# RG-LRU gate projections as paired 64-row matmuls over compact weights, with partition-half DMAs to reassemble the gates

A Trainium2 kernel in Tile, reviewed for correctness before it was run.

## The reference

~~~python
import math
import jax, jax.numpy as jnp
from jax import lax
import numpy as np
D_MODEL = 1024
BATCH = 1
SEQ = 256
DEPTH = 1
DEC_BATCH = 1
DEC_SEQ = 1024
PAST_LEN = 128
N_MIXERS = 2
GRID_W = 64
N_HEADS = 16
HEAD_DIM = D_MODEL // N_HEADS
WIN_ROWS = 8
WIN_COLS = 16
D_RNN = D_MODEL
N_BLOCKS = 16
BLOCK = D_RNN // N_BLOCKS
CONV_W = 4
CONV_LEFT = 2
LRU_C = 8.0
D_FF = 4 * D_MODEL
EPS = 1e-6
kernel_name = "hybrid_rglru_natten_encoder"
def rms_norm(x, g):
    xf = x.astype(jnp.float32)
    y = xf * lax.rsqrt(jnp.mean(xf * xf, axis=-1, keepdims=True) + EPS)
    return (y * g.astype(jnp.float32)).astype(x.dtype)
def centred_dwconv(x, w, b):
    S = x.shape[1]
    xp = jnp.pad(x, ((0, 0), (CONV_LEFT, CONV_W - 1 - CONV_LEFT), (0, 0)))
    y = b
    for k in range(CONV_W):
        y = y + xp[:, k:k + S] * w[k]
    return y
def block_diag_linear(x, w, b):
    B, S, _ = x.shape
    xb = x.reshape(B, S, N_BLOCKS, BLOCK)
    y = jnp.einsum('bsni,nij->bsnj', xb, w) + b
    return y.reshape(B, S, D_RNN)
def _lin_combine(left, right):
    a1, b1 = left
    a2, b2 = right
    return (a1 * a2, a2 * b1 + b2)
def rglru_direction(x, wa, ba, wx, bx, lam, reverse):
    r = jax.nn.sigmoid(block_diag_linear(x, wa, ba).astype(jnp.float32))
    i = jax.nn.sigmoid(block_diag_linear(x, wx, bx).astype(jnp.float32))
    log_a = LRU_C * r * jax.nn.log_sigmoid(lam.astype(jnp.float32))
    a = jnp.exp(log_a)
    mult = jnp.sqrt(-jnp.expm1(2.0 * log_a))
    b = mult * i * x.astype(jnp.float32)
    _, h = lax.associative_scan(_lin_combine, (a, b), axis=1, reverse=reverse)
    return h
def rglru_mixer(x, w_in, conv_w, conv_b,
                fwd_wa, fwd_ba, fwd_wx, fwd_bx, fwd_lam,
                bwd_wa, bwd_ba, bwd_wx, bwd_bx, bwd_lam, w_out):
    u = x @ w_in
    xr, gate = u[..., :D_RNN], u[..., D_RNN:]
    xr = centred_dwconv(xr, conv_w, conv_b)
    h = (rglru_direction(xr, fwd_wa, fwd_ba, fwd_wx, fwd_bx, fwd_lam, False)
         + rglru_direction(xr, bwd_wa, bwd_ba, bwd_wx, bwd_bx, bwd_lam, True))
    return (h.astype(x.dtype) * jax.nn.gelu(gate)) @ w_out
def na_mixer(x, w_qkv, rpb, w_o):
    B, S, D = x.shape
    rows = S // GRID_W
    kh = min(WIN_ROWS, rows)
    qkv = (x @ w_qkv).reshape(B, rows, GRID_W, 3, N_HEADS, HEAD_DIM)
    q = qkv[:, :, :, 0] * (HEAD_DIM ** -0.5)
    k = qkv[:, :, :, 1]
    v = qkv[:, :, :, 2]
    cols = np.arange(GRID_W)
    cs = np.clip(cols - WIN_COLS // 2, 0, GRID_W - WIN_COLS)
    col_idx = cs[:, None] + np.arange(WIN_COLS)[None, :]
    col_off = col_idx - cols[:, None]
    rpb_col = rpb[:, :, col_off + WIN_COLS - 1]
    def row_step(args):
        r, q_r = args
        rs = jnp.clip(r - kh // 2, 0, rows - kh)
        k_nb = lax.dynamic_slice_in_dim(k, rs, kh, axis=1)[:, :, col_idx]
        v_nb = lax.dynamic_slice_in_dim(v, rs, kh, axis=1)[:, :, col_idx]
        s = jnp.einsum('bchd,bicjhd->bhcij', q_r, k_nb).astype(jnp.float32)
        row_off = rs + jnp.arange(kh) - r
        bias = rpb_col[:, row_off + WIN_ROWS - 1]
        s = s + jnp.transpose(bias, (0, 2, 1, 3)).astype(jnp.float32)[None]
        p = jax.nn.softmax(s.reshape(B, N_HEADS, GRID_W, kh * WIN_COLS), axis=-1)
        p = p.reshape(B, N_HEADS, GRID_W, kh, WIN_COLS).astype(v.dtype)
        return jnp.einsum('bhcij,bicjhd->bchd', p, v_nb)
    o = lax.map(row_step, (jnp.arange(rows), jnp.moveaxis(q, 1, 0)))
    o = jnp.moveaxis(o, 0, 1).reshape(B, S, D)
    return o @ w_o
def sq_relu_mlp(x, w_up, w_down):
    h = jax.nn.relu(x @ w_up)
    return (h * h) @ w_down
def setup_inputs(seed: int = 0) -> dict:
    key = jax.random.key(seed)
    ks = iter(jax.random.split(key, 40))
    def nrm(shape, scale):
        return jax.random.normal(next(ks), shape, jnp.float32) * scale
    def gain(n):
        return 1.0 + 0.02 * jax.random.normal(next(ks), (n,), jnp.float32)
    def lam():
        a0 = jax.random.uniform(next(ks), (D_RNN,), jnp.float32, minval=0.9, maxval=0.999)
        return jnp.log(a0) - jnp.log1p(-a0)
    d = {}
    d['x_prompt'] = nrm((BATCH, SEQ, D_MODEL), 1.0)
    d['x_sample'] = nrm((DEC_BATCH, DEC_SEQ, D_MODEL), 1.0)
    d['l0_norm_mix'] = gain(D_MODEL)
    d['l0_w_in'] = nrm((D_MODEL, 2 * D_RNN), D_MODEL ** -0.5)
    d['l0_conv_w'] = nrm((CONV_W, D_RNN), CONV_W ** -0.5)
    d['l0_conv_b'] = nrm((D_RNN,), 0.01)
    for dirn in ('fwd', 'bwd'):
        d['l0_%s_wa' % dirn] = nrm((N_BLOCKS, BLOCK, BLOCK), BLOCK ** -0.5)
        d['l0_%s_ba' % dirn] = nrm((N_BLOCKS, BLOCK), 0.01)
        d['l0_%s_wx' % dirn] = nrm((N_BLOCKS, BLOCK, BLOCK), BLOCK ** -0.5)
        d['l0_%s_bx' % dirn] = nrm((N_BLOCKS, BLOCK), 0.01)
        d['l0_%s_lam' % dirn] = lam()
    d['l0_w_out'] = nrm((D_RNN, D_MODEL), D_RNN ** -0.5)
    d['l0_norm_ffn'] = gain(D_MODEL)
    d['l0_w_up'] = nrm((D_MODEL, D_FF), D_MODEL ** -0.5)
    d['l0_w_down'] = nrm((D_FF, D_MODEL), D_FF ** -0.5)
    d['l1_norm_mix'] = gain(D_MODEL)
    d['l1_w_qkv'] = nrm((D_MODEL, 3 * D_MODEL), D_MODEL ** -0.5)
    d['l1_rpb'] = nrm((N_HEADS, 2 * WIN_ROWS - 1, 2 * WIN_COLS - 1), 0.1)
    d['l1_w_o'] = nrm((D_MODEL, D_MODEL), D_MODEL ** -0.5)
    d['l1_norm_ffn'] = gain(D_MODEL)
    d['l1_w_up'] = nrm((D_MODEL, D_FF), D_MODEL ** -0.5)
    d['l1_w_down'] = nrm((D_FF, D_MODEL), D_FF ** -0.5)
    d['final_norm'] = gain(D_MODEL)
    return d
def reference(x_prompt, x_sample,
              l0_norm_mix, l0_w_in, l0_conv_w, l0_conv_b,
              l0_fwd_wa, l0_fwd_ba, l0_fwd_wx, l0_fwd_bx, l0_fwd_lam,
              l0_bwd_wa, l0_bwd_ba, l0_bwd_wx, l0_bwd_bx, l0_bwd_lam,
              l0_w_out, l0_norm_ffn, l0_w_up, l0_w_down,
              l1_norm_mix, l1_w_qkv, l1_rpb, l1_w_o, l1_norm_ffn, l1_w_up, l1_w_down,
              final_norm):
    def mix0(h):
        return rglru_mixer(h, l0_w_in, l0_conv_w, l0_conv_b,
                           l0_fwd_wa, l0_fwd_ba, l0_fwd_wx, l0_fwd_bx, l0_fwd_lam,
                           l0_bwd_wa, l0_bwd_ba, l0_bwd_wx, l0_bwd_bx, l0_bwd_lam, l0_w_out)
    def mix1(h):
        return na_mixer(h, l1_w_qkv, l1_rpb, l1_w_o)
    layers = [
        (mix0, l0_norm_mix, l0_norm_ffn, l0_w_up, l0_w_down),
        (mix1, l1_norm_mix, l1_norm_ffn, l1_w_up, l1_w_down),
    ]
    def trunk(x):
        for i in range(DEPTH):
            mix, g_mix, g_ffn, w_up, w_down = layers[i]
            x = x + mix(rms_norm(x, g_mix))
            x = x + sq_relu_mlp(rms_norm(x, g_ffn), w_up, w_down)
        return rms_norm(x, final_norm)
    y_prompt = trunk(x_prompt)
    y_sample = trunk(x_sample)
    return (y_prompt, y_sample)
_drawn_inputs = setup_inputs
def setup_inputs(seed=0):
    import zlib
    import numpy as np
    out = dict(_drawn_inputs(seed))
    spreads = {}
    factors = {'l0_norm_mix': 3.525,
     'l0_fwd_ba': 42.576,
     'l0_fwd_bx': 37.929,
     'l0_bwd_ba': 45.784,
     'l0_bwd_bx': 36.786,
     'l0_norm_ffn': 9.797,
     'final_norm': 9.496,
     'l0_conv_b': 4.171}
    for name, (base, spread) in spreads.items():
        noise = np.random.default_rng([zlib.crc32(name.encode()), seed]).standard_normal(out[name].shape)
        drawn = base * np.exp(spread * noise) if base else spread * noise
        out[name] = __import__('jax').numpy.asarray(drawn.astype(out[name].dtype))
    for name, factor in factors.items():
        out[name] = (out[name] * factor).astype(out[name].dtype)
    return out
~~~

## The kernel before

This version passed the check below.

Parts that the change does not touch are left out, as marked.

~~~python
from contextlib import ExitStack
import concourse.bass as bass
import concourse.tile as tile
from concourse import mybir
from concourse._compat import with_exitstack
from concourse.masks import make_identity
F32 = mybir.dt.float32
F32R = mybir.dt.float32r
AF = mybir.ActivationFunctionType
ALU = mybir.AluOpType
P = 128
D = 1024
KD = D // P
NS = 1024
NP = 256
FF = 4096
MF = FF // P
EPS = 1e-6
CHUNKS = ((0, 512), (512, 512), (1024, 256))
V_G1, V_CW, V_CB, V_GB, V_LAM, V_G2, V_GF, NV = 0, 8, 40, 48, 80, 96, 104, 112
@with_exitstack
def kernel_body(
    ctx: ExitStack,
    tc: tile.TileContext,
    xT: bass.AP,
    vec: bass.AP,
    w_in: bass.AP,
    w_gate: bass.AP,
    w_out: bass.AP,
    w_up: bass.AP,
    w_down: bass.AP,
    y_out: bass.AP,
):
    nc = tc.nc
    V, A, T, SP, G = nc.vector, nc.scalar, nc.tensor, nc.sync, nc.gpsimd
    perm = ctx.enter_context(tc.tile_pool(name="perm", bufs=1))
    slots = ctx.enter_context(tc.tile_pool(name="slots", bufs=1))
    dram = ctx.enter_context(tc.tile_pool(name="dram", bufs=1, space=bass.MemoryType.DRAM))
    early = ExitStack()
    small = [early.enter_context(tc.tile_pool(name="small", bufs=1))]
    psum = ctx.enter_context(tc.tile_pool(name="psum", bufs=8, space=bass.MemoryType.PSUM))
    def s4(shape, dt, name):
        return slots.tile(shape, dt, tag="s4", bufs=49, name=name)
    def s1(shape, dt, name):
        return small[0].tile(shape, dt, tag="s1", bufs=22 if small[0].name == "small" else 4, name=name)
    def ps():
        return psum.tile([P, 512], F32, tag="ps", name="ps")
    ident = perm.tile([P, P], F32, tag="ident", name="ident")
    ones = perm.tile([P, P], F32, tag="ones", name="ones")
    onesr = perm.tile([P, P], F32R, tag="onesr", name="onesr")
    colh = perm.tile([P, 6], F32R, tag="colh", name="colh")
    coll = perm.tile([P, 6], F32R, tag="coll", name="coll")
    vt = perm.tile([P, NV], F32, tag="vt", name="vt")
    eps = perm.tile([P, 1], F32, tag="eps", name="eps")
    sm = perm.tile([P, 32], F32, tag="sm", name="sm")
    cd = sm[:, 0:16]
    cdh = sm[:, 16:32]
    tmp = perm.tile([P, 64], F32, tag="tmp", name="tmp")
    ltmp = perm.tile([P, 64], F32, tag="ltmp", name="ltmp")
    def split_tiles(i):
        n = CHUNKS[i][1]
        kk = 1024 // n
        out = []
        for w in "hl":
            ts = [s4([P, kk, n], F32R, f"x{w}{i}_{j}") for j in range(KD // kk)]
            out.append([ts[k // kk][:, k % kk] for k in range(KD)])
        return out
    def f32(ap):
        return ap.bitcast(F32)
    def mm3(out, wh, wl, xh, xl, first=True, last=True, more=False):
        T.matmul(out, wh, xh, start=first, stop=False, skip_group_check=more)
        T.matmul(out, wh, xl, start=False, stop=False, skip_group_check=more)
        T.matmul(out, wl, xh, start=False, stop=last, skip_group_check=more)
    def proj(out, w, x):
        for k in range(KD):
            mm3(out, w[0][:, k], w[1][:, k], x[0][k], x[1][k], k == 0, k == KD - 1)
    WS = [P, KD, P]
    def w_load(src, name, shape=WS):
        raw = s4(shape, F32, name)
        SP.dma_start(out=raw, in_=src)
        return raw
    def w_hi(raw, name):
        h = s4(list(raw.shape), F32R, name)
        A.activation(h, raw, AF.Copy)
        return h
    def w_lo(raw, h, name, eng=None):
        l = s4(list(raw.shape), F32R, name)
        (eng or V).tensor_tensor(l, raw, f32(h), ALU.subtract)
        return l
    def w_split(raw, name, eng=None):
        h = w_hi(raw, name + "h")
        return h, w_lo(raw, h, name + "l", eng)
    def col_sum(src, n, pt=None):
        pt = ps() if pt is None else pt
        for j in range(n // P):
            T.matmul(pt[:, j:j + 1], src[:, j * P:(j + 1) * P], ones[:, 0:1], start=True, stop=True)
        return pt[:, :n // P]
    def rsqrt_cols(dst, tm, pt):
        A.activation(dst, pt, AF.Sqrt, scale=1.0 / D, bias=eps)
        V.reciprocal(dst, dst)
        V.scalar_tensor_tensor(out=tm, in0=dst, scalar=-0.5 / D, in1=dst, op0=ALU.mult, op1=ALU.mult)
        V.scalar_tensor_tensor(out=tm, in0=pt, scalar=EPS * D, in1=tm, op0=ALU.add, op1=ALU.mult)
        V.scalar_tensor_tensor(out=dst, in0=tm, scalar=1.5, in1=dst, op0=ALU.add, op1=ALU.mult)
    def col_split(col):
        nt = col.shape[1]
        ch, cl = colh[:, :nt], coll[:, :nt]
        V.tensor_copy(ch, col)
        V.tensor_tensor(cl, col, f32(ch), ALU.subtract)
        return ch, cl
    def diag(col, n):
        return diag_of(*col_split(col))
    def diag_of(ch, cl):
        nt = ch.shape[1]
        dg = s4([P, 2, nt, P], F32R, "dg")
        for j, c in enumerate((ch, cl)):
            V.tensor_tensor(dg[:, j], ident[:, None, :].to_broadcast([P, nt, P]),
                            f32(c)[:, :, None].to_broadcast([P, nt, P]), ALU.mult)
        return dg
    def expand(dg, pt=None):
        pt = ps()[:, :dg.shape[2] * P] if pt is None else pt
        for j in range(2):
            T.matmul(pt, onesr, dg[:, j].rearrange("p t j -> p (t j)"), start=j == 0, stop=j == 1)
        return pt
    raws = {}
    R = {}
    def load_x(i, js, step=None):
        o, n = CHUNKS[i]
        kk = 1024 // n
        for j in js:
            r = s4([P, kk, n], F32, f"xr{i}_{j}")
            for q in range(0, kk, step or kk):
                ks = slice(j * kk + q, j * kk + q + (step or kk))
                SP.dma_start(out=r[:, q:q + (step or kk)], in_=xT[:, ks, o:o + n])
            raws[i, j] = r
    def split_x(i, ks=range(KD)):
        o, n = CHUNKS[i]
        kk = 1024 // n
        if i not in xhl:
            xhl[i] = split_tiles(i)
        xh, xl = xhl[i]
        for k in ks:
            src = raws[i, k // kk][:, k % kk]
            g = vt[:, V_G1 + k:V_G1 + k + 1]
            A.activation(xh[k], src, AF.Copy, scale=g)
            V.scalar_tensor_tensor(out=xl[k], in0=src, scalar=g, in1=f32(xh[k]), op0=ALU.mult, op1=ALU.subtract)
    def square_x(i, js=None):
        o, n = CHUNKS[i]
        kk = 1024 // n
        for j in range(KD // kk) if js is None else js:
            A.activation(raws[i, j], raws[i, j], AF.Square)
    def sum_x_head(i):
        for j in (1, 2):
            V.tensor_tensor(raws[i, 0], raws[i, 0], raws.pop((i, j)), ALU.add)
    def sum_x(i):
        kk = 1024 // CHUNKS[i][1]
        rs = [raws.pop((i, j)) for j in range(KD // kk) if (i, j) in raws]
        for r in rs[1:]:
            V.tensor_tensor(rs[0], rs[0], r, ALU.add)
# ... lines 159 to 163 left out
    def cols(i):
        o, n = CHUNKS[i]
        return slice(o // P, (o + n) // P)
    def R_cols(c, pt):
        dst, tm = tmp[:, 16 + c.start:16 + c.stop], tmp[:, 32 + c.start:32 + c.stop]
        rsqrt_cols(dst, tm, pt)
        return col_split(dst)
    def R_rows(i, dg, pt):
        A.activation(R[i], expand(dg, pt), AF.Copy)
    BOTH = (0, 1)
    xr, cc, chl, gwt, graw, ri, at = {}, {}, {}, [], {}, {}, {}
    WX, WG, WO, Y = {}, {}, {}, {}
    pX, pG = {}, {}
    def pair(name, dt=F32):
        return s4([P, NS], dt, name + "s"), s1([P, NP], dt, name + "p")
    def x_proj(m, i):
        pt = ps()
        proj(pt[:, :CHUNKS[i][1]], WX[m], xhl[i])
        pX[m, i] = pt
    def g_proj(m, i):
        pt = ps()
        proj(pt[:, :CHUNKS[i][1]], WG[m], xhl[i])
        pG[m, i] = pt
    def x_alloc(m):
        xr[m] = pair(f"xr{m}")
    def x_evac(m, i):
        o, n = CHUNKS[i]
        dst = xr[m][0][:, o:o + n] if i < 2 else xr[m][1]
        V.tensor_tensor(dst, pX.pop((m, i))[:, :n], R[i], ALU.mult)
    def conv0(m, parts=BOTH, eng=None):
        if m not in cc:
            cc[m] = pair(f"c{m}")
        for p in parts:
            cx, xx, n = cc[m][p], xr[m][p], (NS, NP)[p]
            col = V_CW + 16 + m
            if eng is V:
                V.tensor_scalar(out=cx, in0=xx, scalar1=vt[:, col:col + 1], scalar2=vt[:, V_CB + m:V_CB + m + 1],
                                op0=ALU.mult, op1=ALU.add)
            else:
                A.activation(cx, xx, AF.Identity, scale=vt[:, col:col + 1], bias=vt[:, V_CB + m:V_CB + m + 1])
    def conv_taps(m, parts=BOTH):
        for p in parts:
            cx, xx, n = cc[m][p], xr[m][p], (NS, NP)[p]
            for k in (0, 1, 3):
                col = V_CW + 8 * k + m
                a, b = max(0, 2 - k), n - max(0, k - 2)
                V.scalar_tensor_tensor(out=cx[:, a:b], in0=xx[:, a + k - 2:b + k - 2], scalar=vt[:, col:col + 1], in1=cx[:, a:b],
                                       op0=ALU.mult, op1=ALU.add)
    def c_hi(m, parts=BOTH):
        if m not in chl:
            chl[m] = [pair(f"ch{m}", F32R), pair(f"cl{m}", F32R)]
        for p in parts:
            A.activation(chl[m][0][p], cc[m][p], AF.Copy)
    def c_lo(m, parts=BOTH):
        for p in parts:
            V.tensor_tensor(chl[m][1][p], cc[m][p], f32(chl[m][0][p]), ALU.subtract)
    def gate_load(m):
        graw[m] = s1([P, 4, 64], F32, f"gr{m}")
        SP.dma_start(out=graw[m], in_=w_gate[m])
    def gate_hi(m):
        g = gwt[m % 2]
        for rows in (slice(0, 64), slice(64, 128)):
            A.activation(g[rows, 0, :, rows], graw[m][rows], AF.Copy)
    def gate_lo(m):
        g = gwt[m % 2]
        r = graw.pop(m)
        for rows in (slice(0, 64), slice(64, 128)):
            V.tensor_tensor(g[rows, 1, :, rows], r[rows], f32(g[rows, 0, :, rows]), ALU.subtract)
    def gates(m, order):
        g = gwt[m % 2]
        h, l = chl[m]
        if m not in ri:
            ri[m] = [None] * 4
        for q, i in order:
            if ri[m][q] is None:
                ri[m][q] = pair(f"g{m}_{q}")
            t = ri[m][q]
            bcol = V_GB + 8 * q + m
            o, n = CHUNKS[i]
            pt = ps()
            ch, cl = (h[0][:, o:o + n], l[0][:, o:o + n]) if i < 2 else (h[1], l[1])
            mm3(pt[:, :n], g[:, 0, q], g[:, 1, q], ch, cl)
            dst = t[0][:, o:o + n] if i < 2 else t[1]
            A.activation(dst, pt[:, :n], AF.Sigmoid, bias=vt[:, bcol:bcol + 1])
    def ix(m, d, parts=BOTH):
        for p in parts:
            it = ri[m][2 * d + 1][p]
            V.tensor_tensor(it, it, cc[m][p], ALU.mult)
    def decay(m, d, parts=BOTH):
        if (m, d) not in at:
            at[m, d] = pair(f"a{m}_{d}")
        col = 8 * d + m
        for p in parts:
            ax, rx = at[m, d][p], ri[m][2 * d][p]
            A.activation(ax, rx, AF.Exp, scale=cd[:, col:col + 1])
            A.activation(rx, rx, AF.Tanh, scale=cdh[:, col:col + 1])
    def roots(m, d, parts=BOTH):
        for p in parts:
            rx = ri[m][2 * d][p]
            A.activation(rx, rx, AF.Sqrt)
    def scan(m, d, parts=BOTH):
        for p in parts:
            ax, rx, bx = at[m, d][p], ri[m][2 * d][p], ri[m][2 * d + 1][p]
            V.scalar_tensor_tensor(out=rx, in0=ax, scalar=1.0, in1=rx, op0=ALU.add, op1=ALU.mult)
            V.tensor_tensor(bx, bx, rx, ALU.mult)
            if d == 0:
                V.tensor_tensor_scan(rx, ax, bx, 0.0, ALU.mult, ALU.add)
            else:
                V.tensor_tensor_scan(rx[:, ::-1], ax[:, ::-1], bx[:, ::-1], 0.0, ALU.mult, ALU.add)
    def h_sum(m, parts=BOTH):
        for p in parts:
            V.tensor_tensor(ri[m][0][p], ri[m][0][p], ri[m][2][p], ALU.add)
    def g_evac(m, i):
        o, n = CHUNKS[i]
        if m not in Y:
            Y[m] = pair(f"Y{m}")
        V.tensor_tensor(yx(i, m), pG.pop((m, i))[:, :n], R[i], ALU.mult)
    def gelu(m, parts=BOTH):
        for p in parts:
            A.activation(Y[m][p], Y[m][p], AF.Gelu_apprx_tanh)
    def y_mul(m, parts=BOTH):
        for p in parts:
            V.tensor_tensor(Y[m][p], Y[m][p], ri[m][0][p], ALU.mult)
    def wx_load(m):
        raws["X", m] = w_load(w_in[m], f"wX{m}")
    def wg_load(m):
        raws["G", m] = w_load(w_in[KD + m], f"wG{m}")
    def wx_hi(m):
        WX[m] = [w_hi(raws["X", m], f"wX{m}h")]
    def wx_lo(m, eng=None):
        WX[m].append(w_lo(raws.pop(("X", m)), WX[m][0], f"wX{m}l", eng))
    def wg_hi(m):
        WG[m] = [w_hi(raws["G", m], f"wG{m}h")]
    def wg_lo(m, eng=None):
        WG[m].append(w_lo(raws.pop(("G", m)), WG[m][0], f"wG{m}l", eng))
    def yx(i, k):
        o, n = CHUNKS[i]
        return Y[k][0][:, o:o + n] if i < 2 else Y[k][1]
    yhl, sqa, xres = {}, {}, {}
    def y_hi(i, k, hi=None):
# ... lines 304 to 306 left out
        elif k % 2 == 0:
            yhl["t"] = s4([P, 4, n], F32R, f"yhl{i}_{k}")
            t = yhl["t"][:, 0:2]
        else:
            t = yhl["t"][:, 2:4]
        if hi is V:
            V.tensor_copy(t[:, 0], yx(i, k))
        else:
            A.activation(t[:, 0], yx(i, k), AF.Copy)
        yhl[i, k] = t
    def y_lo(i, k):
        t = yhl[i, k]
        V.tensor_tensor(t[:, 1], yx(i, k), f32(t[:, 0]), ALU.subtract)
    def y_split(i, k, hi=None):
        y_hi(i, k, hi)
# ... lines 322 to 324 left out
    def wo_split(m, hi=None):
        raw = raws.pop(("O", m))
        if hi is V:
            h = s4(WS, F32R, f"wo{m}h")
            V.tensor_copy(h, raw)
            WO[m] = h, w_lo(raw, h, f"wo{m}l")
        else:
            WO[m] = w_split(raw, f"wo{m}")
    def xres_load(i, j):
        o, n = CHUNKS[i]
        kk = 1024 // n
        r = s4([P, kk, n], F32, f"xres{i}_{j}")
        SP.dma_start(out=r, in_=xT[:, j * kk:(j + 1) * kk, o:o + n])
        for q in range(kk):
            xres[i, j * kk + q] = r[:, q]
    pO = {}
    def o_mm(i, m, ks):
        if (i, m) not in pO:
            pO[i, m] = ps()
        pt = pO[i, m][:, :CHUNKS[i][1]]
        wh, wl = WO[m]
        for k in ks:
            t = yhl[i, k]
            mm3(pt, wh[:, k], wl[:, k], t[:, 0], t[:, 1], k == 0, k == KD - 1)
    def o_evac(i, m):
        V.tensor_tensor(yx(i, m), pO.pop((i, m))[:, :CHUNKS[i][1]], xres.pop((i, m)), ALU.add)
    def x1_sq(i, m):
        sq_add(i, m, yx(i, m))
    def sq_add(i, m, src, eng=None):
        n = CHUNKS[i][1]
        if m == 0:
            sqa[i] = s4([P, 512], F32, f"sqa{i}")
            A.activation(sqa[i][:, :n], src, AF.Square)
        else:
            sq = s4([P, 512], F32, f"sq{i}_{m}")
            A.activation(sq[:, :n], src, AF.Square)
            (eng or V).tensor_tensor(sqa[i][:, :n], sqa[i][:, :n], sq[:, :n], ALU.add)
    vcol = {}
    def norm_cols(i, pt):
        c = cols(i)
        dst, tm = tmp[:, 16 + c.start:16 + c.stop], tmp[:, 32 + c.start:32 + c.stop]
        rsqrt_cols(dst, tm, pt)
        return dst
    def sq_cols(i):
        n = CHUNKS[i][1]
        vcol[i] = diag(norm_cols(i, col_sum(sqa.pop(i), n)), n)
    def x1_rows(i):
        vcol[i] = expand(vcol[i])
    WU, XO, hid = {}, {}, {}
    hb = []
    PARTS = ("B11", "B21", "B22", "T1", "T2", "T3", "T4")
    def xo_alloc(name):
        hl = [[s4([P, 2, 512], F32R, f"xo{name}{w}{j}") for j in range(2)] for w in "hl"]
        XO[name] = [[ts[k // 2][:, k % 2] for k in range(4)] for ts in hl]
    def xo_hi(name, k, src):
        A.activation(XO[name][0][k], src, AF.Copy)
    def xo_lo(name, k, src):
        V.tensor_tensor(XO[name][1][k], src, f32(XO[name][0][k]), ALU.subtract)
    def x1_spill(i, m):
        xd[i, m] = dram.tile([P, CHUNKS[i][1]], F32, name=f"xd{i}_{m}")
        SP.dma_start(out=xd[i, m], in_=yx(i, m))
    def x1_scale(i, m):
        a = yx(i, m)
        V.scalar_tensor_tensor(out=a, in0=a, scalar=vt[:, V_G2 + m:V_G2 + m + 1], in1=vcol[i], op0=ALU.mult, op1=ALU.mult)
    def x1_norm(i, ms):
        for m in ms:
            x1_scale(i, m)
            if i == 2:
                A.activation(x1hl[2][0][m], yx(2, m), AF.Copy)
            else:
                xo_hi(("B11", "B21")[m // 4], m % 4, yx(i, m))
        for m in ms:
            if i == 2:
                V.tensor_tensor(x1hl[2][1][m], yx(2, m), f32(x1hl[2][0][m]), ALU.subtract)
            else:
                xo_lo(("B11", "B21")[m // 4], m % 4, yx(i, m))
    def up_load(t):
        raws["U", t] = w_load(w_up[t], f"wu{t}")
    def up_sums(j, eng=G, ws=(0, 1)):
        r0, r1 = raws.pop(("V", j), None) or (raws["U", 2 * j], raws["U", 2 * j + 1])
        if 1 not in ws:
            raws["V", j] = r0, r1
        for w in ws:
            raws["S", j, w] = s4([P, 2, 4, P], F32, f"wus{w}{j}")
        sa, sb = (raws.get(("S", j, w)) for w in range(2))
        if 0 in ws:
            eng.tensor_tensor(sa[:, 0], r1[:, 0:4], r1[:, 4:8], ALU.add)
            eng.tensor_tensor(sa[:, 1], sa[:, 0], r0[:, 0:4], ALU.subtract)
        if 1 in ws:
            eng.tensor_tensor(sb[:, 0], r0[:, 0:4], r1[:, 0:4], ALU.subtract)
            eng.tensor_tensor(sb[:, 1], r0[:, 4:8], sa[:, 1], ALU.subtract)
    def row_split(t, lo=None):
        WU["R", t] = w_split(raws.pop(("U", t)), f"wu{t}", lo)
    def sum_split(j, w, lo=None):
        WU["S", j, w] = w_split(raws["S", j, w], f"wus{w}{j}", lo)
# ... lines 420 to 425 left out
    def up_prod(j, pt, w, x, first):
        h, l = up_w(j, w)
        for k in range(4):
            mm3(pt, h[:, k], l[:, k], XO[x][0][k], XO[x][1][k], first and k == 0, k == 3, not first)
    def h_tile(name, shape=(P, 512)):
        return hb[0].tile(list(shape), F32, tag="h2", bufs=12, name=name)
    def up_short_mm(t):
        pt = bank["p", t] = ps()[:, :NP]
        proj(pt, WU["R", t], x1hl[2])
    def up_short_ev(t):
        if t % 2 == 0:
            hid[t // 2, "p"] = h_tile(f"hp{t}", (P, 2, NP))
        h = hid[t // 2, "p"][:, t % 2]
        A.activation(h, bank.pop(("p", t)), AF.Relu)
        A.activation(h, h, AF.Square)
    def up_short(t):
        up_short_mm(t)
        up_short_ev(t)
    bank = {}
    def sq_relu(h, src):
        A.activation(h, src, AF.Relu)
        A.activation(h, h, AF.Square)
    WX7 = {1: ("A11", "B11"), 2: ("A12", "B21"), 6: ("S2", "T2"), 5: ("S1", "T1"), 7: ("S3", "T3"), 3: ("S4", "B22"), 4: ("A22", "T4")}
    CHAIN = {1: "X", 6: "X", 7: "X", 4: "X", 5: "Y", 3: "Y", 2: "Z"}
    def up_mm(j, p):
        c = j, CHAIN[p]
        first = c not in bank
        if first:
            bank[c] = ps()
        up_prod(j, bank[c], *WX7[p], first)
    def up_ev(j, p, act=True):
        pt = bank[j, CHAIN[p]]
        if p in (1, 6, 7):
            n = {1: "B11", 6: "B12", 7: "B22"}[p]
            hid[j, n] = h_tile(f"h{n}_{j}")
            A.activation(hid[j, n], pt, AF.Copy)
        if p in (2, 7, 3):
            t = hid[j, {2: "B11", 7: "B22", 3: "B12"}[p]]
            V.tensor_tensor(t, bank[j, "Y"] if p == 7 else bank.pop((j, CHAIN[p])), t, ALU.add)
            if act:
                sq_relu(t, t)
        if p == 4:
            hid[j, "B21"] = h_tile(f"h21_{j}")
            sq_relu(hid[j, "B21"], bank.pop((j, "X")))
    def up_step(j, p):
        up_mm(j, p)
        up_ev(j, p)
    def h_sums(j):
        for n in ("T1", "T2", "T4"):
            hid[j, n] = h_tile(f"h{n}_{j}")
        b = {n: hid[j, n] for n in ("B11", "B12", "B21", "B22", "T1", "T2", "T4")}
        V.tensor_tensor(b["T1"], b["B12"], b["B11"], ALU.subtract)
        V.tensor_tensor(b["T2"], b["B22"], b["T1"], ALU.subtract)
        V.tensor_tensor(b["B12"], b["B22"], b["B12"], ALU.subtract)
        V.tensor_tensor(b["T4"], b["B21"], b["T2"], ALU.subtract)
        hid[j, "T3"] = hid.pop((j, "B12"))
    hd = {}
    def h_store(j, names=PARTS + ("p",)):
        for n in names:
            t = hid.pop((j, n))
            hd[j, n] = dram.tile(list(t.shape), F32, name=f"hd{j}{n}")
            SP.dma_start(out=hd[j, n], in_=t)
    wd, dr = {}, {}
    def dn_load(j):
        dr[j] = [w_load(w_down[2 * j + t], f"wd{2 * j + t}") for t in range(2)]
    def dn_sums(j):
        d0, d1 = dr[j]
        s = s4([P, 2, 4, P], F32, f"wds{j}")
        G.tensor_tensor(s[:, 0], d0[:, 4:8], d1[:, 4:8], ALU.add)
        G.tensor_tensor(s[:, 1], s[:, 0], d0[:, 0:4], ALU.subtract)
        G.tensor_tensor(d0[:, 4:8], d0[:, 0:4], d0[:, 4:8], ALU.subtract)
        G.tensor_tensor(d1[:, 0:4], d1[:, 0:4], s[:, 1], ALU.subtract)
        dr[j] = {"S1": s[:, 0], "S2": s[:, 1], "S3": d0[:, 4:8], "S4": d1[:, 0:4]}
    def dn_store(j):
        for n, src in dr.pop(j).items():
            wd[j, n] = dram.tile([P, 4, P], F32, name=f"wd{j}{n}")
            SP.dma_start(out=wd[j, n], in_=src)
    def dn_w(j, name):
        if name[0] == "A":
# ... lines 505 to 507 left out
    def final_rows(i):
        n = CHUNKS[i][1]
        vcol[i] = expand(vcol[i])
        if i > 0:
            t = s4([P, n], F32, "fs")
            A.activation(t, vcol[i], AF.Copy)
            vcol["s", i] = t
    def out_dma(i, m):
        o, n = CHUNKS[i]
        SP.dma_start(out=y_out[m, :, o:o + n], in_=yx(i, m))
    def final_out(i, m, eng=None):
        o, n = CHUNKS[i]
        a = yx(i, m)
        g = vt[:, V_GF + m:V_GF + m + 1]
        if eng is G:
            G.tensor_tensor(a, a, vcol["s", i], ALU.mult)
        else:
            V.scalar_tensor_tensor(out=a, in0=a, scalar=g, in1=vcol[i], op0=ALU.mult, op1=ALU.mult)
        if i == 0:
            out_dma(0, m)
    def final_gain(i, m):
        A.activation(yx(i, m), yx(i, m), AF.Copy, scale=vt[:, V_GF + m:V_GF + m + 1])
    with tc.manual_schedule():
        xhl = {}
        A.dma_start(out=vt, in_=vec)
        wraw = [[s4([P, KD // 2, P], F32, f"w{m}{c}") for c in "ab"] for m in range(2)]
        def w_part(m, k0, k1):
            return wraw[m][k0 // 4][:, k0 % 4:k0 % 4 + k1 - k0]
        def part_load(eng, m, k0, k1):
            eng.dma_start(out=w_part(m, k0, k1), in_=w_in[m, :, k0:k1])
        def x_tile_load(eng, k, n=1):
            if k % 2 == 0:
                raws[0, k // 2] = s4([P, 2, 512], F32, f"xr0_{k // 2}")
            eng.dma_start(out=raws[0, k // 2][:, k % 2:k % 2 + n], in_=xT[:, k:k + n, :512])
        part_load(SP, 0, 0, 4)
        x_tile_load(SP, 0)
        x_tile_load(SP, 1)
        part_load(SP, 1, 0, 4)
        x_tile_load(SP, 2, 2)
        part_load(SP, 0, 4, 8)
        part_load(SP, 1, 4, 8)
        x_tile_load(SP, 4, 2)
        x_tile_load(SP, 6, 2)
        load_x(1, [0, 1, 2, 3])
        load_x(2, [0, 1])
        wg_load(0)
        gate_load(0)
        wx_load(2)
        wg_load(1)
        gate_load(1)
        G.memset(ones, 1.0)
        G.memset(eps, EPS)
        G.tensor_copy(onesr, ones)
        make_identity(nc, ident)
        for j in range(2):
            gwt.append(s4([P, 2, 4, P], F32R, f"gw{j}"))
            G.memset(f32(gwt[j]), 0.0)
        lamv = vt[:, V_LAM:V_LAM + 16]
        e, z, z2, acc = (ltmp[:, 16 * j:16 * j + 16] for j in range(4))
        A.activation(e, lamv, AF.Abs)
        A.activation(e, e, AF.Exp, scale=-1.0)
        G.tensor_scalar(out=z, in0=e, scalar1=2.0, scalar2=None, op0=ALU.add)
        pR0 = ps()
        for m in range(2):
            WX[m] = [s4(WS, F32R, f"wX{m}{w}") for w in "hl"]
        for i in range(3):
            for m in range(2):
                pX[m, i] = ps()
        pm = ps()
        def part_split(m, k0, k1):
            ks = slice(k0, k1)
            A.activation(WX[m][0][:, ks], w_part(m, k0, k1), AF.Copy)
            V.tensor_tensor(WX[m][1][:, ks], w_part(m, k0, k1), f32(WX[m][0][:, ks]), ALU.subtract)
        def x_steps(m, i, ks, pt=None, W=WX):
            pt = pX[m, i] if pt is None else pt
            for k in ks:
                mm3(pt[:, :CHUNKS[i][1]], W[m][0][:, k], W[m][1][:, k], xhl[i][0][k], xhl[i][1][k], k == 0, k == KD - 1)
        def g_steps(m, i, ks):
            if (m, i) not in pG:
                pG[m, i] = ps()
            x_steps(m, i, ks, pG[m, i], WG)
        part_split(0, 0, 1)
        for k in range(KD):
            split_x(0, [k])
            if k == 0:
                part_split(0, 1, 4)
            if k == 1:
                part_split(1, 0, 4)
            if k == 3:
                part_split(0, 4, 8)
# ... lines 598 to 600 left out
            elif k == 1:
                x_steps(0, 0, [1])
                x_steps(1, 0, [0, 1])
            else:
                for m in range(2):
                    x_steps(m, 0, [k])
# ... lines 607 to 619 left out
        ALL = range(KD)
# ... lines 621 to 628 left out
        square_x(1, (0, 1))
        dg = diag_of(*R_cols(slice(0, 4), pm[:, 0:4]))
        square_x(1, (2, 3))
        square_x(2)
# ... lines 633 to 635 left out
        wg_lo(0)
        R_s, R_p = pair("R")
        R.update({0: R_s[:, :512], 1: R_s[:, 512:], 2: R_p})
        R_rows(0, dg, pR0)
# ... lines 640 to 650 left out
        col_sum(sq[1], 256, pm[:, 8:10])
        g_steps(0, 0, range(6, KD))
        ch, cl = R_cols(slice(4, 10), pm[:, 4:10])
        dg = [diag_of(ch[:, o:e], cl[:, o:e]) for o, e in ((0, 4), (4, 6))]
        gate_lo(0)
        wx_lo(2)
        g_steps(0, 1, range(4))
        R_rows(1, dg[0], ps())
        R_rows(2, dg[1], pm[:, 256:512])
        del pm, dg
        g_steps(0, 1, range(4, KD))
        x_evac(0, 1)
        x_evac(0, 2)
        x_evac(1, 1)
        x_evac(1, 2)
        conv0(0)
        g_steps(0, 2, ALL)
        wg_hi(1)
        conv_taps(0, (0,))
        c_hi(0, (0,))
        conv_taps(0, (1,))
        c_hi(0, (1,))
        c_lo(0)
        conv0(1)
        x_proj(2, 0)
        for i in range(3):
            g_evac(0, i)
        x_alloc(2)
        x_evac(2, 0)
        wg_lo(1)
        wx_load(3)
        for m in range(KD - 2):
            if m == 0:
                gates(m, [(q, i) for q in range(4) for i in range(2)] + [(q, 2) for q in range(4)])
            else:
                gates(m, [(q, i) for q in range(4) for i in range(3)])
            chl.pop(m)
            if m == 1:
                wx_load(4)
            else:
                if m == 2:
                    conv0(3)
                conv_taps(m + 1)
            ix(m, 0)
            ix(m, 1)
            cc.pop(m)
            if m > 1:
                if m > 2:
                    wx_lo(m + 2)
                if m + 3 < KD:
                    wx_load(m + 3)
            for i in range(1 + (m == 1), 3 if m else 0):
                g_proj(m, i)
            for i in range(m == 0, 3):
                x_proj(m + 2, i)
            if m > 1:
                g_evac(m, 1)
            if m > 0:
                wg_lo(m + 1)
            wg_load(m + 2)
            gate_load(m + 2)
            if m > 0:
                g_evac(m, 2)
            g_proj(m + 1, 0)
            if m == 0:
                g_proj(1, 1)
                c_hi(m + 1)
                gate_hi(m + 1)
                c_lo(m + 1)
                gate_lo(m + 1)
                for p, i in ((0, 1), (1, 2)):
                    x_evac(2, i)
                    conv0(2, (p,), V)
                    conv_taps(2, (p,))
            decay(m, 0)
            decay(m, 1)
            roots(m, 0)
            roots(m, 1)
            scan(m, 0)
            if m > 0:
                c_hi(m + 1)
                gate_hi(m + 1)
            if m + 3 < KD:
                wx_hi(m + 3)
            wg_hi(m + 2)
            if m > 0:
                c_lo(m + 1)
            if m > 0:
                x_alloc(m + 2)
                x_evac(m + 2, 0)
            if m > 0:
                gate_lo(m + 1)
            if m > 0:
                x_evac(m + 2, 1)
                x_evac(m + 2, 2)
            else:
                wx_lo(3)
                for i in range(2):
                    g_evac(1, i)
            if m == 1:
                wx_lo(4)
                g_evac(2, 0)
            scan(m, 1)
            if m > 1:
                g_evac(m + 1, 0)
            h_sum(m)
            gelu(m)
            y_mul(m)
            if m > 1:
                conv0(m + 2)
        m, n = KD - 2, KD - 1
        gates(m, [(q, i) for q in range(4) for i in range(3)])
        chl.pop(m)
        for k in range(4):
            wo_load(k)
        wg_lo(n)
        conv_taps(n)
        c_hi(n)
        gate_hi(n)
        ix(m, 0)
        c_lo(n)
        gate_lo(n)
        ix(m, 1)
        cc.pop(m)
        for i in (1, 2):
            g_proj(m, i)
        for i in (1, 2):
            g_evac(m, i)
        for i in (2, 0, 1):
            g_proj(n, i)
        for d in BOTH:
            decay(m, d)
        for d in BOTH:
            roots(m, d)
        g_evac(n, 2)
        wo_split(0, V)
        wo_split(1, V)
        scan(m, 0)
        for k in range(KD - 2):
            y_split(2, k)
        wo_split(2)
        wo_split(3)
        gates(n, [(q, i) for i in range(3) for q in range(4)])
        chl.pop(n)
        g_evac(n, 0)
        g_evac(n, 1)
        for k in range(4, KD):
            wo_load(k)
        scan(m, 1)
        for k in range(KD - 2):
            y_split(0, k)
        h_sum(m)
        ix(n, 0)
        ix(n, 1)
        cc.pop(n)
        for k in range(4):
            o_mm(2, k, range(KD - 2))
        for k in range(4):
            o_mm(0, k, range(KD - 2))
        for d in BOTH:
            decay(n, d)
        for d in BOTH:
            roots(n, d)
        gelu(m)
        gelu(n)
        for j in range(2):
            xres_load(2, j)
        whi = {k: w_hi(raws["O", k], f"wo{k}h") for k in range(4, KD - 1)}
        def o_done(i, m):
            o_evac(i, m)
            x1_spill(i, m)
        x1hl = {2: split_tiles(2)}
        xd = {}
        scan(n, 0, (1,))
        scan(n, 1, (1,))
        scan(n, 0, (0,))
# ... lines 827 to 836 left out
        for k in range(4, KD):
            WO[k] = whi[k], w_lo(raws.pop(("O", k)), whi[k], f"wo{k}l")
            if k == 5:
                for j in range(4):
# ... lines 841 to 856 left out
        for m in range(KD):
            o_mm(0, m, range(KD - 1 if m < 4 else 0, KD))
            for k in (2 * m, 2 * m + 1) if m < 4 else ():
                y_split(1, k)
                x1_sq(2, k)
# ... lines 862 to 869 left out
        for m in range(KD):
            o_mm(1, m, range(KD))
            WO.pop(m)
            if m == 0:
                sq_cols(0)
# ... lines 875 to 897 left out
        hb.append(late.enter_context(tc.tile_pool(name="hid", bufs=1, reuse_waits="tile")))
        NJ = MF // 2
        def t2_chain(k):
            x1_scale(1, k + 4)
            x1_scale(1, k)
            V.tensor_tensor(yx(0, k), yx(1, k), yx(0, k), ALU.subtract)
            V.tensor_tensor(t2f[k], yx(1, k + 4), yx(0, k), ALU.subtract)
            xo_hi("T2", k, t2f[k])
        up_short_mm(0)
# ... lines 907 to 946 left out
        for k in range(4):
            V.tensor_tensor(yx(1, k), yx(1, k + 4), yx(1, k), ALU.subtract)
            xo_hi("T3", k, yx(1, k))
        up_ev(1, 6)
# ... lines 951 to 1002 left out
        PHASES = (("A11", "B11"), ("A12", "B21"), ("S1", "T1"), ("S4", "B22"), ("S2", "T2"), ("S3", "T3"), ("A22", "T4"))
# ... lines 1004 to 1072 left out
        def down_step(s, pts, first):
# ... lines 1074 to 1077 left out
            return h, l
        def down_short(s, hl, t, pts, first, last):
            j = s % NJ
            xh, xl = (x[:, j % 2] for x in short[t, j // 2])
# ... lines 1082 to 1093 left out
        for s, (f, j) in enumerate(steps):
# ... lines 1095 to 1130 left out
            if f == 0:
                U = [s4([P, 2, 512], F32, f"U{m}") for m in range(2)]
                U = [U[m // 2][:, m % 2] for m in range(4)]
# ... lines 1134 to 1258 left out
def kernel(**inputs):
# ... lines 1260 to 1266 left out
    for name, a in _layout(inputs).items():
        a = _np.ascontiguousarray(a)
        arrays[f"in_{name}_dram"] = a
        args.append(nc.dram_tensor(f"in_{name}_dram", a.shape, _mybir.dt.from_np(a.dtype), kind="ExternalInput").ap())
    args.append(nc.dram_tensor("out_0_dram", (KD, P, NS + NP), F32, kind="ExternalOutput").ap())
# ... lines 1272 to 1277 left out
~~~

## The change

Each gate weight tile is block-diagonal with two 64x64 blocks, so half of every 128-row gate matmul multiplied zeros. The change keeps only the dense blocks in `gwt` and issues each product as two K=64 matmuls, one per row half. Each matmul produces both gates of a direction for one block in its own PSUM bank. The low block's gates are stored in swapped order so that the input gate already lands on its own partitions, and SBUF-to-SBUF DMAs move the other halves into place. A small `gb` table holds the biases in the matching order, and `ix` and `wx_lo` are reordered to cover the DMA latency.

~~~diff
--- before.py
+++ after.py
@@ -50,8 +50,9 @@
     onesr = perm.tile([P, P], F32R, tag="onesr", name="onesr")
     colh = perm.tile([P, 6], F32R, tag="colh", name="colh")
     coll = perm.tile([P, 6], F32R, tag="coll", name="coll")
     vt = perm.tile([P, NV], F32, tag="vt", name="vt")
+    gb = perm.tile([P, 2, 2, 8], F32, tag="gb", name="gb")
     eps = perm.tile([P, 1], F32, tag="eps", name="eps")
     sm = perm.tile([P, 32], F32, tag="sm", name="sm")
     cd = sm[:, 0:16]
     cdh = sm[:, 16:32]
@@ -216,36 +217,51 @@
             A.activation(chl[m][0][p], cc[m][p], AF.Copy)
     def c_lo(m, parts=BOTH):
         for p in parts:
             V.tensor_tensor(chl[m][1][p], cc[m][p], f32(chl[m][0][p]), ALU.subtract)
+    LO, HI = slice(0, 64), slice(64, 128)
     def gate_load(m):
         graw[m] = s1([P, 4, 64], F32, f"gr{m}")
-        SP.dma_start(out=graw[m], in_=w_gate[m])
+        SP.dma_start(out=graw[m][HI], in_=w_gate[m, HI])
+        dst = graw[m][LO].rearrange("p (d j) c -> p d j c", j=2)
+        src = w_gate[m, LO].rearrange("p (d j) c -> p d j c", j=2)
+        for j in BOTH:
+            SP.dma_start(out=dst[:, :, j], in_=src[:, :, 1 - j])
     def gate_hi(m):
-        g = gwt[m % 2]
-        for rows in (slice(0, 64), slice(64, 128)):
-            A.activation(g[rows, 0, :, rows], graw[m][rows], AF.Copy)
+        A.activation(gwt[m % 2][:, 0], graw[m], AF.Copy)
     def gate_lo(m):
         g = gwt[m % 2]
-        r = graw.pop(m)
-        for rows in (slice(0, 64), slice(64, 128)):
-            V.tensor_tensor(g[rows, 1, :, rows], r[rows], f32(g[rows, 0, :, rows]), ALU.subtract)
+        V.tensor_tensor(g[:, 1], graw.pop(m), f32(g[:, 0]), ALU.subtract)
     def gates(m, order):
         g = gwt[m % 2]
         h, l = chl[m]
         if m not in ri:
             ri[m] = [None] * 4
-        for q, i in order:
-            if ri[m][q] is None:
-                ri[m][q] = pair(f"g{m}_{q}")
-            t = ri[m][q]
-            bcol = V_GB + 8 * q + m
+        mix, last = {}, None
+        for d, i in order:
+            if d not in mix:
+                ri[m][2 * d + 1] = pair(f"g{m}_{2 * d + 1}")
+                mix[d] = pair(f"gm{m}_{d}")
+                ri[m][2 * d] = pair(f"g{m}_{2 * d}")
             o, n = CHUNKS[i]
-            pt = ps()
+            banks = ps(), ps()
             ch, cl = (h[0][:, o:o + n], l[0][:, o:o + n]) if i < 2 else (h[1], l[1])
-            mm3(pt[:, :n], g[:, 0, q], g[:, 1, q], ch, cl)
-            dst = t[0][:, o:o + n] if i < 2 else t[1]
-            A.activation(dst, pt[:, :n], AF.Sigmoid, bias=vt[:, bcol:bcol + 1])
+            for k, (w, x) in enumerate(((0, ch), (0, cl), (1, ch))):
+                for pt, rows in zip(banks, (LO, HI)):
+                    T.matmul(pt[:, :n], g[rows, w, 2 * d:2 * d + 2].rearrange("p q c -> p (q c)"), x[rows],
+                             start=k == 0, stop=k == 2)
+            for j, (pt, t) in enumerate(zip(banks, (ri[m][2 * d + 1], mix[d]))):
+                dst = t[0][:, o:o + n] if i < 2 else t[1]
+                A.activation(dst, pt[:, :n], AF.Sigmoid, bias=gb[:, d, j, m:m + 1])
+            if i:
+                p = i - 1
+                it, mt, rt = ri[m][2 * d + 1][p], mix[d][p], ri[m][2 * d][p]
+                SP.dma_start(out=rt[LO], in_=it[HI])
+                SP.dma_start(out=rt[HI], in_=mt[LO])
+                if last:
+                    SP.dma_start(out=last[0][HI], in_=last[1][HI])
+                last = it, mt
+        SP.dma_start(out=last[0][HI], in_=last[1][HI])
     def ix(m, d, parts=BOTH):
         for p in parts:
             it = ri[m][2 * d + 1][p]
             V.tensor_tensor(it, it, cc[m][p], ALU.mult)
@@ -554,15 +570,18 @@
         gate_load(0)
         wx_load(2)
         wg_load(1)
         gate_load(1)
+        vb = vec[:, V_GB:V_GB + 32].rearrange("p (d q m) -> p d q m", d=2, q=2)
+        for j, (rows, src) in enumerate(((LO, LO), (HI, HI))):
+            SP.dma_start(out=gb[LO, :, j], in_=vb[src, :, 1 - j])
+            SP.dma_start(out=gb[HI, :, j], in_=vb[src, :, j])
         G.memset(ones, 1.0)
         G.memset(eps, EPS)
         G.tensor_copy(onesr, ones)
         make_identity(nc, ident)
         for j in range(2):
-            gwt.append(s4([P, 2, 4, P], F32R, f"gw{j}"))
-            G.memset(f32(gwt[j]), 0.0)
+            gwt.append(s4([P, 2, 4, 64], F32R, f"gw{j}"))
         lamv = vt[:, V_LAM:V_LAM + 16]
         e, z, z2, acc = (ltmp[:, 16 * j:16 * j + 16] for j in range(4))
         A.activation(e, lamv, AF.Abs)
         A.activation(e, e, AF.Exp, scale=-1.0)
@@ -680,24 +699,25 @@
         wg_lo(1)
         wx_load(3)
         for m in range(KD - 2):
             if m == 0:
-                gates(m, [(q, i) for q in range(4) for i in range(2)] + [(q, 2) for q in range(4)])
+                gates(m, [(d, i) for d in BOTH for i in range(2)] + [(d, 2) for d in BOTH])
             else:
-                gates(m, [(q, i) for q in range(4) for i in range(3)])
+                gates(m, [(d, i) for d in BOTH for i in range(3)])
             chl.pop(m)
             if m == 1:
                 wx_load(4)
             else:
                 if m == 2:
                     conv0(3)
                 conv_taps(m + 1)
-            ix(m, 0)
-            ix(m, 1)
-            cc.pop(m)
+            if m > 2:
+                wx_lo(m + 2)
+            if m:
+                ix(m, 0)
+                ix(m, 1)
+                cc.pop(m)
             if m > 1:
-                if m > 2:
-                    wx_lo(m + 2)
                 if m + 3 < KD:
                     wx_load(m + 3)
             for i in range(1 + (m == 1), 3 if m else 0):
                 g_proj(m, i)
@@ -717,8 +737,11 @@
                 c_hi(m + 1)
                 gate_hi(m + 1)
                 c_lo(m + 1)
                 gate_lo(m + 1)
+                ix(m, 0)
+                ix(m, 1)
+                cc.pop(m)
                 for p, i in ((0, 1), (1, 2)):
                     x_evac(2, i)
                     conv0(2, (p,), V)
                     conv_taps(2, (p,))
@@ -758,9 +781,9 @@
             y_mul(m)
             if m > 1:
                 conv0(m + 2)
         m, n = KD - 2, KD - 1
-        gates(m, [(q, i) for q in range(4) for i in range(3)])
+        gates(m, [(d, i) for d in BOTH for i in range(3)])
         chl.pop(m)
         for k in range(4):
             wo_load(k)
         wg_lo(n)
@@ -789,9 +812,9 @@
         for k in range(KD - 2):
             y_split(2, k)
         wo_split(2)
         wo_split(3)
-        gates(n, [(q, i) for i in range(3) for q in range(4)])
+        gates(n, [(d, i) for i in range(3) for d in BOTH])
         chl.pop(n)
         g_evac(n, 0)
         g_evac(n, 1)
         for k in range(4, KD):
~~~

## The check

The check is the build for the chip, then a run in the instruction-level simulator with its race detector on. The run must end, and the outputs must be finite and agree with the reference within bounds. The ways it can end:

A. it passes
B. a data race: two accesses to the same memory (SBUF, PSUM or DRAM) that nothing orders, a PSUM bank conflict among them
C. a semaphore race: a wait that different increments can meet, or an increment or clear that is not ordered with a wait and can change what the wait sees
D. deadlock or hang: instructions wait on each other for ever, whether the build finds the cycle, the simulator stops, or the run times out
E. NaN or inf turns up in an output or on the way
F. wrong values: finite, but they differ from the reference by more than the check allows
G. a read of memory that was never written or still holds another tile's data, or an access out of bounds
H. the build refuses the kernel: no space, an operand or instruction that the hardware rules do not allow, or a check of the builder such as low-precision accumulation
I. the chip stops the program with an error

## The review, before the run

**Gate layout.** `gate_load` swaps the pair only for `LO` (`dst[:, :, j]` from `src[:, :, 1 - j]`).
- The LO bank holds i(low) on partitions 0-63 and r(low) on 64-127.
- The HI bank, with unswapped weights, holds r(high) on 0-63 and i(high) on 64-127.
- The copies `rt[LO] <- it[HI]`, `rt[HI] <- mt[LO]` and `it[HI] <- mt[HI]` therefore restore r and i on their own channels.
- The flattened `(q c)` weight slice is contiguous in `[P, 2, 4, 64]`, and both operands start at partition 0 or 64 together.

**Bias.** `gb[LO,:,0]` is vb[LO, x], and `gb[HI,:,0]` is vb[LO, a]. `gb[LO,:,1]` is vb[HI, a], and `gb[HI,:,1]` is vb[HI, x]. All four match the bank contents. The `(d q m)` split agrees with the old column `V_GB + 8 * q + m`.

**In-place overwrite of `it[HI]`.** The DMA into `it[HI]` must follow the DMA that reads it. It is emitted later on the same tile, so Tile's WAR tracking adds a completion wait. Queue order is not relied on. `ix` and `decay` come after the closing `SP.dma_start(out=last[0][HI], in_=last[1][HI])`.

**Coverage of `last`.** Every `i` of 1 or 2 queues one (d, part), and the next such step or the final line emits it. All three orders visit chunk 0 before chunk 1 for each d, so a part-0 DMA sees both column halves written.

**Uninitialised reads.** The `gwt` memset is gone, but `gate_hi` and `gate_lo` now write all of `[:, 0]` and `[:, 1]`. `rt` is filled by two half copies, and `gb` by four DMAs.

**PSUM.** LO and HI go to different banks, so different row tiles never share a bank. By the Trainium skill's PSUM page, sharing one bank and quadrant would be a collision. Each bank has its own `start=k == 0`. Two banks per step out of 8 fit. No pX or pG is held at `gates(m)` for m up to 6, and two pG banks are held at `gates(n)`.

**s4 slots (49).** Counts at `gates(5)`:
- xhl 20, R 1, gwt 2, xr6 1, cc5 and cc6 2, chl 2, Y 6, WX7 2, WG5 2, G6 2: total 40.
- Direction 0 adds three, giving 43. `mix[0]`'s large tile dies at step (0, 2), so direction 1 ends near 45.
- `gates(6)` starts at 39 and `gates(0)` at 35, adding at most six.
- At `gates(n)` the xhl tiles are already dead.

**s1 slots (22).** `gates(6)` reaches about 20. `gates(n)` reaches about 21: Y 8, ri6 3, at 1, chl 2, cc 1, plus six. `R_p` is dead there, because `g_evac(n, 2)` comes earlier. This is tight but fits.

**Deadlock.** Each wait, including slot releases and SP DMAs, points to an instruction earlier in program order. The moved `wx_lo(m + 2)` still finds its raw and hi tiles from the previous trip. The delayed `ix(0)` still precedes `decay` and the scan, and keeps `cc[0]` only a little longer.

**SBUF space.** `gb` adds 128 bytes per partition. Slots 200704, `hid` 24576 and perm about 2850 give about 228130 bytes per partition. The late pools are partly hidden, so some doubt remains.

**Numerics.** The same three hi/lo products are accumulated; only the zero terms are dropped. The sigmoid input and the float32 copies are unchanged.

**Least trusted place.** The tightest points are the s1 count at `gates(n)` and the builder's acceptance of float32r matmuls with 64 rows starting at partition 64. Nothing shown forbids the latter: M is the full 128 columns and the output starts at partition 0. No line breaks either point.

Chances: A 84%, B 3%, C 1%, D 4%, E 0.5%, F 2%, G 1%, H 4%, I 0.5%.
Forecast: A.

## The result

The version passed the check. It also gave the right result on a Trainium2 chip.

## Which parts matter

Each of these was run through the same check:

- the change without its part at lines 558 to 564 (from `G.memset(ones, 1.0)`) of the kernel before: was refused by the build ("AssertionError: activation free size mismatch: AP[0] has 512 elements per partition, AP[1] has 256 elements per partition /   line 1293, in kernel: kernel_body(tc, *args) /   line 664, in kernel_body: gate_hi(0)")

## Why

The change holds because three rearrangements agree with each other: weight columns, bias columns and the copies that put the gate halves on their own channels.

**Weights.** `gate_load` copies the `HI` rows unchanged and exchanges each direction's pair for the `LO` rows with `src[:, :, 1 - j]`. The low block's bank then has i on partitions 0-63 and r on 64-127, and the high block's bank has r on 0-63 and i on 64-127. i(low) and i(high) are therefore already on their own channels. What remains is to move both halves of r into `rt`, and i(high) into the top half of `it`.

**Bias.** The sigmoid runs before any copy, so the bias must follow the bank and not the channel. The four `gb` DMAs do this: `gb[HI, :, 0]`, for example, takes `vb[LO, :, 0]`, the r bias of the low block, which is what the low bank holds there. Keeping the old `vt` column would have given finite but wrong gates.

**The shared half.** `it[HI]` first holds r(low) and later i(high). `SP.dma_start(out=rt[LO], in_=it[HI])` reads it, and `SP.dma_start(out=last[0][HI], in_=last[1][HI])` overwrites it at the next step whose `i` is 1 or 2, or after the loop. Both name the same tile, so Tile records a write after a read and makes the second wait. Issued the other way round, `rt[LO]` would have received i(high). The line after the loop completes the last (direction, part). Without it, that part would keep r(low) in the place of i(high).

**Column halves.** Part 0's copies of r are issued at `i == 1` and its copy of i(high) at a later step, each over the full 1024 columns. All three orders visit chunk 0 before chunk 1 in each direction, so both column halves are written by then. An order with chunk 1 first would have read unwritten columns.

**PSUM.** `banks = ps(), ps()` puts the two row halves in separate banks, each with its own `start=k == 0`. The Trainium skill's page on PSUM says that writes from different row tiles into one bank and quadrant collide, and that a second opening matmul clears the first group's written bits. A 512-column chunk fills a bank by itself, so two groups could have shared a bank only at the 256-column chunk, and there the bank would have been open to both.

**Zero fill.** The old tile was 128 columns wide and needed `G.memset(f32(gwt[j]), 0.0)` for the off-diagonal blocks. The new `[P, 2, 4, 64]` tile has none, and `gate_hi` and `gate_lo` each write a whole half of it, so the memset can go.

The one run with a part left out shows how that tile shape is tied to the new `gate_hi`. With the old allocation, and without the four `gb` loads that the diff puts at the head of the same lines, the build stopped in `gate_hi(0)`: "AP[0] has 512 elements per partition, AP[1] has 256 elements per partition". That is 4 x 128 in the destination against 4 x 64 in `graw`. It stops before any gate matmul, so it says nothing about the swap, the biases or the copies.

**Slots.** Each direction adds a `mix` pair, and the `s4` and `s1` counts in the review stay at or below 49 and 22. The pass confirms that the build found no deadlock over slots and had enough space. It does not show how much was left.

Not settled: no run leaves out the deferred copy or the moved `ix` and `wx_lo`, and the run without the `gb` loads stopped before any gate bias was used. That each is needed, or what each one's absence would do, rests on reading the code (not run).

## On a chip

A simulator pass by itself leaves open how real row tiles and DMA completion behave in time; the Trainium skill's page on DMA engines says that nothing orders DMAs across the 16 engines and that sharing a queue is no substitute for waiting on a completion semaphore. Here the kernel also gave the right result on a Trainium2 chip, which covers the runs made there and no other timing.

## The review in hindsight

The forecast was right. The deciding step was to trace what each bank holds ("The LO bank holds i(low) on partitions 0-63 and r(low) on 64-127") and to check the three copies and four bias DMAs against it. The remark that "Queue order is not relied on" rests on Tile's WAR tracking, which orders the overwrite of `it[HI]`.

Two points were thinner than the rest. The deadlock paragraph states that "Each wait, including slot releases and SP DMAs, points to an instruction earlier in program order" without walking one chain. The new copies sit on the SP queue between weight loads, so the chain from SP to the sigmoid to the matmul to an earlier SP load deserved a sentence. The acceptance of float32r matmuls with 64 rows starting at partition 64 was left as unforbidden; the pass closed it.

## What to carry to other kernels

When a matmul is re-packed so that its outputs land on other partitions, write down what each bank's rows hold and check weights, biases and the copies back against that one table. When a copy overwrites a half that another copy still reads, find the tracked dependency or the wait that orders them. Put concurrent row tiles in separate PSUM banks, and when a compact tile replaces a zero-padded one, change its allocation and every writer together, as the refused build shows.
